# A change to a kernel

A Trainium2 kernel in raw Bass. Each change is traced through the code before it is run; then its result is given, and at the end why.

## The inputs

From the reference program:

~~~python
D_MODEL = 1024
BATCH = 1
SEQ = 256
DEPTH = 2
HEAD_DIM = 64
A_HEADS = D_MODEL // 256
B_HEADS = D_MODEL // 256
C_HEADS = D_MODEL // 128
A_WIDTH = A_HEADS * HEAD_DIM
B_WIDTH = B_HEADS * HEAD_DIM
C_WIDTH = C_HEADS * HEAD_DIM
D_MIX = A_WIDTH + B_WIDTH + C_WIDTH
CHUNK = 128
LN_EPS = 1e-5
RW_DECAY_LORA = 64
RW_A_LORA = 64
RW_GATE_LORA = 128
GN_EPS = 64e-5
C_KV_GROUPS = 2
C_Q_PER_GROUP = C_HEADS // C_KV_GROUPS
C_KV_WIDTH = C_KV_GROUPS * HEAD_DIM
CMP_BLOCK = 32
CMP_STRIDE = 16
CMP_HIDDEN = 2 * HEAD_DIM
SLC_BLOCK = 64
SLC_TOPK = 16
WINDOW = 512
Q_BLOCK = 128
NEG_INF = -1e30
FORCE = 1e4
ROPE_THETA = 500000.0
ROPE_DIM = HEAD_DIM // 4
D_FF = 2816
N_EXPERTS = 8
TOP_K = 2
PLE_DIM = 256
RMS_EPS = 1e-6
N_DENSE = (DEPTH + 1) // 2
N_MOE = DEPTH // 2
A_SIZES = (A_WIDTH, A_WIDTH)
B_SIZES = (B_WIDTH, B_WIDTH, B_WIDTH, RW_DECAY_LORA, RW_A_LORA, RW_GATE_LORA)
C_SIZES = (C_WIDTH,) + (C_KV_WIDTH,) * 6 + (3 * C_HEADS,)
A_COLS = 2 * A_WIDTH
NA_HEADS = 8
def setup_inputs(seed=0):
    out = dict(first_inputs(seed))
    for name, value in second_inputs(seed + 1).items():
        if name != "x":
            out[name + "_2"] = value
    return out
def setup_inputs(seed=0):
    import zlib
    import numpy as np
    out = dict(_drawn_inputs(seed))
    spreads = {}
    factors = {'b_gate_2': 8.0,
     'final_g_2': 7.627,
     'na_rpb_2': 12.928,
     'diff_lambda_2': 5.977,
     'diff_subln_g_2': 4.792,
     'gqa_sink_2': 8.0,
     'router_b': 3.525}
    for name, (base, spread) in spreads.items():
        noise = np.random.default_rng([zlib.crc32(name.encode()), seed]).standard_normal(out[name].shape)
        drawn = base * np.exp(spread * noise) if base else spread * noise
        out[name] = __import__('jax').numpy.asarray(drawn.astype(out[name].dtype))
    for name, factor in factors.items():
        out[name] = (out[name] * factor).astype(out[name].dtype)
    return out
~~~

## The kernel

This version passes the check below. Parts that the changes do not touch are left out, as marked.

~~~python
from contextlib import ExitStack
import math
import numpy as np
import concourse.bass as bass
from concourse import mybir
F32 = mybir.dt.float32
F32R = mybir.dt.float32r
I32 = mybir.dt.int32
ACT = mybir.ActivationFunctionType
ALU = mybir.AluOpType
AX = mybir.AxisListType
P = 128
DM = 1024
SEQ = 256
NBLK = SEQ // P
KT = DM // P
HD = 64
# ... lines 18 to 28 left out
RC = 64
NRC = SEQ // RC
# ... lines 31 to 44 left out
        self.sem, self.base, self.step = ctx.enter_context(nc.semaphore(name)), 0, step
# ... lines 46 to 49 left out
class Steps:
    def __init__(self, counter, names):
        self.counter, self.base, self.names, self.at = counter, counter.base, list(names), 0
        counter.advance(len(self.names))
    def mark(self, name):
        assert self.names[self.at] == name, (self.names[self.at], name)
        self.at += 1
        return self.counter.sem, 1
    def __call__(self, name):
        return self.counter.sem, self.base + self.names.index(name) + 1
# ... lines 60 to 135 left out
        first, last = self.range[name]
# ... lines 137 to 162 left out
        self.bank = [self.psum[:, 512 * i:512 * (i + 1)] for i in range(8)]
        sig = lambda name, step=1: Signal(nc, ctx, name, step)
        self.pe_step, self.act_step, self.dve_step = sig("pe_step"), sig("act_step"), sig("dve_step")
        self.dve_chain, self.act_chain = sig("dve_chain"), sig("act_chain")
        self.pool_step, self.pool_chain = sig("pool_step"), sig("pool_chain")
        self.product, self.act_stored, self.dve_stored = sig("product"), sig("act_stored"), sig("dve_stored")
# ... lines 169 to 181 left out
        self.rope_step, self.bias_step = sig("rope_step"), sig("bias_step")
# ... lines 183 to 185 left out
    def sb(self, name, shape, dt=F32):
        return self.ctx.enter_context(self.nc.sbuf_tensor(name, shape, dt))
# ... lines 188 to 192 left out
    def c(self, name):
        at, rows, width = CONST_AT[name]
        if at < KEPT_W:
            return self.const[0:rows, at:at + width]
        return self.const1[0:rows, at - KEPT_W:at - KEPT_W + width]
# ... lines 198 to 201 left out
    K.n_sums = n_parts
# ... lines 203 to 215 left out
    at = 0
# ... lines 217 to 279 left out
def write_scratch(K, T, sp):
    arg = K.arg
    sp.wait_ge(*K.bias_step(2))
    sp.dma_start(arg["bias_scratch"], T.bias_rows[:, :]).then_inc(K.scratch_io.sem, 16)
# ... lines 284 to 289 left out
class NormTurn:
    def __init__(self, K, ctx, gain_at, cols, banks, parts=None):
        self.K, self.banks, self.parts, self.n_sums = K, banks, parts, K.n_sums
        self.gain = lambda kt: cols[:, gain_at + kt:gain_at + kt + 1]
        self.stat = K.tmp(ctx, "norm_stat", [P, 3, NBLK])
        self.diag = K.tmp(ctx, "norm_diag", [P, NBLK, P])
    def out(self, kt):
        at = SEQ if self.banks[kt] in self.banks[0:kt] else 0
        return self.K.bank[self.banks[kt]][:, at:at + SEQ]
    def sum(self, v):
        K = self.K
        K.nc.vector.tensor_reduce(self.stat[:, 0, :], K.sums[:, :, 0:self.n_sums], AX.X, ALU.add).then_inc(K.norm_summed.sem, 1)
    def root(self, a):
        K = self.K
        a.wait_ge(*K.norm_summed(1))
        K.nc.scalar.activation(self.stat[:, 1, :], self.stat[:, 0, :], ACT.Sqrt, bias=K.eps[:, 0:1],
                               scale=1.0 / DM).then_inc(K.norm_root.sem, 1)
    def scales(self, v):
        K = self.K
# ... lines 309 to 311 left out
            K.nc.vector.tensor_scalar(self.diag[:, blk, :], K.c("ident"), self.stat[:, 2, blk:blk + 1], None,
                                      ALU.mult).then_inc(K.norm_diag.sem, 1)
    def turn(self, t, kt):
        K = self.K
# ... lines 316 to 324 left out
    def high(self, a, kt):
        K = self.K
        a.wait_ge(*K.norm_turned(kt + 1))
        K.nc.scalar.activation(self.parts[0][:, kt, :], self.out(kt), ACT.Copy, scale=self.gain(kt)).then_inc(K.norm_high.sem, 1)
    def low(self, v, kt):
        K = self.K
# ... lines 331 to 333 left out
    def whole(self, a, kt):
        K = self.K
        a.wait_ge(*K.norm_turned(kt + 1))
        K.nc.scalar.activation(K.hnT[:, kt, :], self.out(kt), ACT.Copy, scale=self.gain(kt)).then_inc(K.norm_low.sem, 1)
# ... lines 338 to 340 left out
        K = self.K
# ... lines 342 to 345 left out
def norm_rows_stage(K, rows, gain, at_sync):
    nc = K.nc
    ctx = ExitStack()
    with ctx:
        stat = K.tmp(ctx, "stat", [P, 3, NBLK])
# ... lines 351 to 354 left out
        with nc.Block() as block:
# ... lines 356 to 360 left out
            def _(a):
                a.wait_ge(*dve("sums"))
                nc.scalar.activation(stat[:, 2, :], stat[:, 1, :], ACT.Sqrt, bias=K.eps[:, 0:1],
                                     scale=1.0 / DM).then_inc(*act.mark("root"))
# ... lines 365 to 368 left out
            def _(v):
                nc.vector.tensor_reduce(stat[:, 1, :], K.sums[:, :, 0:K.n_sums], AX.X, ALU.add).then_inc(*dve.mark("sums"))
# ... lines 371 to 402 left out
    def __init__(self, K, ctx, name, used, slots=2, widths=None, tiles=None, places=None):
        self.K, self.used, self.widths, self.tiles = K, used, widths or {}, tiles or {}
# ... lines 405 to 651 left out
class Block1Tensors:
    def __init__(self, K, ctx):
        sb = lambda name, shape, dt=F32: ctx.enter_context(K.nc.sbuf_tensor(name, shape, dt))
        self.params = sb("layer_params", [P, PARAMS_W])
        at, view = 0, {}
# ... lines 657 to 671 left out
        self.table = sb("bias_table", [32, 12])
        self.bias_rows = sb("bias_rows", [12, 512])
    def new_mixer(self, K, ctx):
        sb = lambda name, shape: K.tmp(ctx, name, shape)
# ... lines 676 to 681 left out
        self.cmp_hidden = sb("cmp_hidden", [P, 2, 2 * NCMP])
        self.kcT = sb("kcT", [P, 2, SEQ])
# ... lines 684 to 689 stand in the diff
            out.append((self.pos_i[:, :], row_to_all(arg["positions"], 0, SEQ)))
        return out
def rope_programs(K, T, turns):
# ... lines 693 to 699 left out
    dve = Steps(K.rope_step, ["sin_in", "cos_in"])
    def by_vector(v):
        L = lambda ins: link(v, K.dve_chain, ins)
# ... lines 703 to 720 left out
def quad(par):
    return slice(par * HD, (par + 1) * HD)
PARITIES = range(2)
NORM_BANKS = (4, 5, 6, 7, 2, 3, 4, 5)
BLOCK1_JOBS = ["z3", "z1", "z0", "z2", "u", "v", "kv", "q0", "q1", "ks", "rope0", "kw", "rope1", "gates", "mix", "rope2", "rope3",
# ... lines 726 to 732 left out
def project_stage(K, T, name, layer):
    nc, W = K.nc, K.weights
    first, _ = W.range[name]
    first_layer = layer == 0
# ... lines 737 to 740 left out
    by_dve = ["q0", "q1", "rope0", "kw", "rope1", "mix", "rope2", "rope3"]
    zb_tile = {"z0": 0, "z1": 2, "z2": 4, "z3": 6}
    q_tile = {"q0": 0, "q1": 2}
    rope_tile = {"rope0": 0, "rope1": 2, "rope2": 4, "rope3": 6}
    def stored(n):
        return K.act_stored(by_act.index(n) + 1) if n in by_act else K.dve_stored(by_dve.index(n) + 1)
    def made(n):
        return K.product(job[n] + 1)
    bank_of = lambda n: K.bank[5 + job[n] % 3]
    ctx = ExitStack()
    with ctx:
        sb = lambda n, shape: K.tmp(ctx, n, shape)
        held = [K.ring_buf[:, (first + HELD_AT + n) % SLOTS, :] for n in range(N_HELD)]
        kcT = T.kcT
        hn = hn_parts(K, ctx)
        norm = NormTurn(K, ctx, vec_at(VEC1, "g_mix", layer), K.cols1, BLOCK1_NORM_BANKS, hn)
# ... lines 757 to 766 stand in the diff
        rT, AT, vT, BT = (z[:, 2 * j:2 * j + 2, :] for j in range(4))
        Wd, g_rows, KdT, bonusT = (two_of(held[1], n) for n in range(4))
# ... lines 769 to 771 left out
        V, B = (zb_flat[:, at:at + 512].rearrange("p (c n) -> p c n", n=P) for at in (1024, 1536))
        Y = B
# ... lines 774 to 776 left out
        kk, sq = two_of(held[2], 2), two_of(held[2], 3)
        low_gate = AkT[:, :, :].rearrange("p c n -> p (c n)")
# ... lines 779 to 785 stand in the diff
        two = lambda bank, b=SEQ: bank[:, 0:2 * b].rearrange("p (a b) -> p a b", b=b)
        by_chunk = lambda t: t.rearrange("p a (b n) -> p (a b) n", n=P)
        per_m = lambda t: t.rearrange("p (m d) -> p m d", d=HD)
        all_m = lambda t: t.rearrange("p c (t d) -> p (c t) d", d=HD)
        mat = lambda t, m: t.rearrange("p c n -> p (c n)")[:, m * HD:(m + 1) * HD]
        of_half = lambda h: range(4 * h, 4 * h + 4)
        ident = lambda par: K.c("ident")[quad(par), quad(par)]
        x_at = lambda m, t: XX[:, m // 4, t, (m % 4) * HD:(m % 4 + 1) * HD]
        level_at = lambda i, m: NL[:, i % 3, m // 4, (m % 4) * HD:(m % 4 + 1) * HD]
        chunks, halves, levels, last_level = range(NRC), range(2), range(1, NLEV), NLEV - 1
        bank = K.bank
        rows_of = {"V": (vT, V[:, :, :], 3), "B": (BT, B[:, :, :], 4), "Kd": (KdT, Kd[:, :, :], 4)}
        pairs_of = {"NT": (BT, AT, 0), "AkT": (KdT, AT, 1), "RbT": (BT, rT, 4), "RkT": (KdT, rT, 4)}
        pe = Steps(K.pe_step, ["decay", "a", "g", "norms", "V", "NT", "AkT", "bonus", ("N0", 0), ("N0", 1)]
                   + [step for i in levels for step in [("NX", i, 0), ("NX", i, 1)]
                      + {1: ["B"], 2: ["Kd"], 3: ["RbT"], 4: ["RkT"], 5: ["Z"]}[i] + [("XNX", i, 0), ("XNX", i, 1)]]
                   + [(n, c) for c in chunks for n in ("rhs", "U", "S", "Y") if (n, c) not in (("rhs", 0), ("S", NRC - 1))])
        act = Steps(K.act_step, ["tanh", "gate", "sig", "a", "g", "root", "W", "Wi", "Wp", "V", "NT", "bonus"]
                    + [("NX", 1, 0), ("NX", 1, 1), "B", ("NX", 2, 0), ("NX", 2, 1), "Kd", "gm_root", ("NX", 3, 0), ("NX", 3, 1),
                       ("NX", 4, 0), ("NX", 4, 1), ("NX", 5, 0), ("NX", 5, 1), "Z"] + [("U", c) for c in chunks] + ["gn_root"])
        dve = Steps(K.dve_step, ["low", "gate", "squares", "run", "run_prev", "clamped", "v", "inputs", ("mask", 0), "AkT",
                                 ("X", 1, 0), ("X", 1, 1), ("X", 2, 0), ("X", 2, 1), "gm_var", ("X", 3, 0), ("X", 3, 1), "RbT",
                                 "v_normed", ("X", 4, 0), ("X", 4, 1), "RkT", ("X", 5, 0), ("X", 5, 1), ("X", 6, 0), ("X", 6, 1)]
                    + [(n, c) for c in chunks for n in ("rhs", "S") if (n, c) != ("S", NRC - 1)] + ["gn_var"])
        pool = Steps(K.pool_step, [("mask", i) for i in levels] + ["shift_ready"])
        with nc.Block() as block:
            @block.sync
            def _(sp):
# ... lines 814 to 816 left out
                sp.wait_ge(*stored("kv"))
# ... lines 818 to 823 left out
                for n, tile, there in (("ks", 4, K.ks_moved), ("kw", 6, K.kw_moved)):
                    sp.wait_ge(*stored(n))
# ... lines 826 to 830 left out
            def _(t):
                mm = nc.tensor.matmul
                def take_bank(n):
                    if job[n] >= 3:
                        t.wait_ge(*stored(jobs[job[n] - 3]))
# ... lines 836 to 895 left out
                def norms():
                    t.wait_ge(*dve("squares"))
                    mm(bank[4][:, :], K.c("per_head"), sq.rearrange("p a b -> p (a b)"), start=True, stop=True).then_inc(*pe.mark("norms"))
# ... lines 899 to 914 left out
                def level_left(i):
                    t.wait_ge(*pool(("mask", i)))
                    if i == 1:
                        t.wait_ge(*act("NT"))
                        t.wait_ge(*dve("AkT"))
# ... lines 920 to 948 left out
                def rotate(n):
                    out, at = take_bank(n), rope_tile[n]
                    if at < 4:
                        t.wait_ge(*stored("q0" if at == 0 else "q1"))
                    else:
                        t.wait_ge(*(K.ks_moved if at == 4 else K.kw_moved)(2))
                        t.wait_ge(*stored("ks" if at == 4 else "kw"))
                    mm(out[:, :], K.c("rotate"), T.qT[:, at:at + 2, :].rearrange("p a b -> p (a b)"),
                       start=True, stop=True).then_inc(K.product.sem, 1)
                def compress_part(k):
                    which, at = divmod(k, 4)
                    if k == 0:
                        take_bank("compress")
                        t.wait_ge(*K.moved(8))
                    src = W.range[f"compress{layer}"][0] + N_HELD + which
                    if at == 0:
                        t.wait_ge(*W.arrived(src))
                    w = W.slab(src, P)
                    out = bank_of("compress")[:, which * 3 * NCMP:(which + 1) * 3 * NCMP].rearrange("p (g n) -> p g n", g=3)
                    for j in range(4 * at, 4 * at + 4):
                        last = mm(out, w[:, j, :], T.cmp_in[:, which, :, 2 * j:2 * j + CMP_STRIDE * (NCMP - 1) + 1:CMP_STRIDE],
                                  start=(j == 0), stop=(j == 15))
                    if k == 7:
                        last.then_inc(K.product.sem, 1)
# ... lines 973 to 975 left out
                s_out = lambda tile, par: bank[2][quad(par), tile * HD:(tile + 1) * HD]
                def chunk_rhs(c):
                    t.wait_ge(*dve(("S", c - 1)))
                    for tile, par, m in heads(c):
                        last = mm(bank[0][quad(par), tile * HD:(tile + 1) * HD], AT[quad(par), tile, in_chunk(c)],
                                  S_[quad(par), c % 2, tile, :], start=True, stop=True)
                    last.then_inc(*pe.mark(("rhs", c)))
                def chunk_solve(c):
                    t.wait_ge(*dve(("rhs", c)))
                    for tile, par, m in heads(c):
                        last = mm(bank[1][quad(par), tile * HD:(tile + 1) * HD], x_at(m, 1)[quad(par)], rhs[quad(par), tile, :],
                                  start=True, stop=True)
                    last.then_inc(*pe.mark(("U", c)))
                def chunk_out(c):
                    t.wait_ge(*act(("U", c)))
                    if c < NRC - 1:
                        for tile, par, m in heads(c):
                            mm(s_out(tile, par), mat(Kd, m)[quad(par)], mat(V, m)[quad(par)], start=True, stop=False,
                               skip_group_check=True)
                            last = mm(s_out(tile, par), mat(B, m)[quad(par)], U[quad(par), c % 2, tile, :], start=False, stop=True,
                                      skip_group_check=True)
                        last.then_inc(*pe.mark(("S", c)))
                    for tile, par, m in heads(c):
                        mm(y_out(m, par), mat(RkT, m)[quad(par)], mat(V, m)[quad(par)], start=True, stop=False, skip_group_check=True)
                        if c:
                            mm(y_out(m, par), rT[quad(par), tile, in_chunk(c)], S_[quad(par), c % 2, tile, :],
                               start=False, stop=False, skip_group_check=True)
                        last = mm(y_out(m, par), mat(RbT, m)[quad(par)], U[quad(par), c % 2, tile, :], start=False, stop=True,
                                  skip_group_check=True)
                    last.then_inc(*pe.mark(("Y", c)))
# ... lines 1006 to 1014 left out
                norms()
# ... lines 1016 to 1021 stand in the diff
                dense("v", 1)
                dense("kv", 0)
                dense("kv", 1)
                dense("q0", 0)
# ... lines 1026 to 1031 stand in the diff
                dense("q1", 0)
                level_left(1)
# ... lines 1034 to 1040 left out
                turn_rows("Kd")
# ... lines 1042 to 1046 left out
                t.wait_ge(*act("Kd"))
# ... lines 1048 to 1058 left out
                rotate("rope2")
                level_left(5)
                t.wait_ge(*dve("RkT"))
                for m in range(2 * NRC):
                    for par in PARITIES:
                        last = mm(bank[4][quad(par), m * HD:(m + 1) * HD], mat(AkT, m)[quad(par)], mat(V, m)[quad(par)],
                                  start=True, stop=True)
                last.then_inc(*pe.mark("Z"))
                rotate("rope3")
                level_right(5)
                compress_part(0)
                t.wait_ge(*dve(("X", NLEV, 0)))
                t.wait_ge(*dve(("X", NLEV, 1)))
                chunk_solve(0)
# ... lines 1073 to 1095 stand in the diff
                def store(n):
                    a.wait_ge(*made(n))
                    src = bank_of(n)
                    if n in zb_tile:
                        ins = copy(T.zb[:, zb_tile[n]:zb_tile[n] + 2, 1:SEQ + 1], two(src))
                    elif n in ("u", "v"):
                        ins = nc.scalar.activation((T.uT if n == "u" else T.v)[:, :, :], two(src), ACT.Gelu_apprx_tanh)
                    elif n == "kv":
                        ins = copy(kcT[:, :, :], two(src))
                    elif n == "ks":
                        copy(T.qT[:, 4, :], src[:, 0:SEQ])
                        ins = copy(T.vrows[:, 0, :, :], two(src[:, SEQ:2 * SEQ], P))
                    elif n == "gates":
                        ins = nc.scalar.activation(T.gates[:, :, :], two(src, 24), ACT.Sigmoid)
                    else:
                        sums = src[:, 0:6 * NCMP].rearrange("p (w n) -> p w n", w=2)
                        link(a, K.act_chain, copy(by_pos[:, :], sums[:, :, 2 * NCMP]))
                        for which in range(2):
                            ins = nc.scalar.activation(T.cmp_hidden[:, which, :], sums[:, which, 0:2 * NCMP], ACT.Gelu_apprx_tanh,
                                                       bias=by_pos[:, which:which + 1])
                    ins.then_inc(K.act_stored.sem, 1)
# ... lines 1117 to 1133 left out
                store("z3")
# ... lines 1135 to 1140 left out
                if first_layer:
                    rope_by_scalar(a)
                S.high(a, 4)
                store("z0")
# ... lines 1145 to 1147 left out
                store("z2")
                a.wait_ge(*pe("g"))
                copy(g_rows, two(bank[2])).then_inc(*act.mark("g"))
                a.wait_ge(*dve("clamped"))
                nc.scalar.activation(sq, sq, ACT.Sqrt).then_inc(*act.mark("root"))
                a.wait_ge(*dve("run"))
                nc.scalar.activation(Wd, run, ACT.Exp, scale=-DECAY).then_inc(*act.mark("W"))
                nc.scalar.activation(Wi, run, ACT.Exp, scale=DECAY).then_inc(*act.mark("Wi"))
                a.wait_ge(*dve("run_prev"))
                nc.scalar.activation(Wp, run_prev, ACT.Exp, scale=-DECAY).then_inc(*act.mark("Wp"))
                S.high(a, 6)
                store("u")
                S.high(a, 7)
                copy_rows("V")
                store("v")
                S.high(a, 8)
                store("kv")
# ... lines 1165 to 1167 left out
                copy(bonus[:, :], bank[4][:, 0:2 * NRC]).then_inc(*act.mark("bonus"))
# ... lines 1169 to 1173 left out
                copy_rows("Kd")
                S.high(a, 11)
                store("ks")
                a.wait_ge(*dve("gm_var"))
                nc.scalar.activation(gm_stat[:, 2, :], gm_stat[:, 1, :], ACT.Sqrt).then_inc(*act.mark("gm_root"))
                left_parts(3)
                left_parts(4)
# ... lines 1181 to 1187 stand in the diff
                    copy(U[:, c % 2, :, :], bank[1][:, 0:P].rearrange("p (t d) -> p t d", d=HD)).then_inc(*act.mark(("U", c)))
                load_sqrt(K)
                a.wait_ge(*dve("gn_var"))
                nc.scalar.activation(stat[:, 2, :], stat[:, 1, :], ACT.Sqrt).then_inc(*act.mark("gn_root"))
                store("compress")
            @block.gpsimd
            def _(g):
                L = lambda ins: link(g, K.pool_chain, ins)
                gn = lambda i: T.gn[:, i, :].unsqueeze(1).broadcast_to([P, NRC, P])
                g.wait_ge(*K.params_in(0))
                g.wait_ge(*act("NT"))
                for i in levels:
                    if i >= 3:
                        g.wait_ge(*(pe(("NX", i - 3, 1)) if i > 3 else dve(("X", 1, 1))))
                    nc.gpsimd.tensor_tensor(NL[:, i % 3, :, :].rearrange("p h (m s) -> p (h m) s", s=RC), all_m(NT),
                                            K.c(f"level{i}").unsqueeze(1).broadcast_to([P, 2 * NRC, RC]),
                                            ALU.mult).then_inc(*pool.mark(("mask", i)))
                g.wait_ge(*act("bonus"))
                nc.gpsimd.tensor_tensor(scale[:, :, :], by_chunk(g_rows), gn(0), ALU.mult)
                L(nc.gpsimd.tensor_tensor(all_m(shift[:, :, :]), all_m(V), bonus[:, :].unsqueeze(2).broadcast_to([P, 2 * NRC, HD]), ALU.mult))
                L(nc.gpsimd.tensor_tensor(shift[:, :, :], shift[:, :, :], gn(1), ALU.add))
                nc.gpsimd.tensor_tensor(shift[:, :, :], shift[:, :, :], by_chunk(g_rows),
                                        ALU.mult).then_inc(*pool.mark("shift_ready"))
            @block.vector
            def _(v):
                L = lambda ins: link(v, K.dve_chain, ins)
                level = lambda n, count: K.c(n).unsqueeze(1).broadcast_to([P, count, RC])
                eye = lambda n: K.c("eye64").unsqueeze(1).broadcast_to([P, n, RC])
                mult = lambda out, x, y: nc.vector.tensor_tensor(out, x, y, ALU.mult)
                by_head = lambda t: t.rearrange("p b (h d) -> p (b h) d", d=HD)
                per_head = lambda s: s.unsqueeze(2).broadcast_to([P, 8, HD])
                def shift_tokens(n):
                    at = zb_tile[n]
                    v.wait_ge(*stored(n))
# ... lines 1222 to 1224 left out
                def masked(n, dst, mask):
                    b = pairs_of[n][2]
                    v.wait_ge(*pe(n))
                    return mult(all_m(dst), per_m(bank[b][:, :]), level(mask, 2 * NRC))
# ... lines 1229 to 1233 left out
                def store(n):
                    v.wait_ge(*made(n))
                    src = bank_of(n)
                    if n in q_tile:
                        ins = nc.vector.tensor_copy(T.qT[:, q_tile[n]:q_tile[n] + 2, :], two(src))
                    elif n == "kw":
                        nc.vector.tensor_copy(T.qT[:, 6, :], src[:, 0:SEQ])
                        ins = nc.vector.tensor_copy(T.vrows[:, 1, :, :], two(src[:, SEQ:2 * SEQ], P))
                    elif n == "mix":
# ... lines 1243 to 1248 stand in the diff
                        mult(rotated, two(src), over(T.sin))
                        L(mult(new, old, over(T.cos)))
                        ins = nc.vector.tensor_tensor(new, new, rotated, ALU.add)
                    ins.then_inc(K.dve_stored.sem, 1)
# ... lines 1253 to 1257 left out
                nc.vector.tensor_copy(T.cmp_in[:, :, 2, 0:32:2], K.cols1[:, pos:pos + 16].unsqueeze(1).broadcast_to([P, 2, 16]))
# ... lines 1259 to 1264 left out
                if first_layer:
# ... lines 1266 to 1282 left out
                nc.vector.tensor_scalar(sq, two(bank[4]), 1e-24, None, ALU.max).then_inc(*dve.mark("clamped"))
# ... lines 1284 to 1288 left out
                L(last)
                L(nc.vector.scalar_tensor_tensor(KdT, KdT, 1.0, k, ALU.add, ALU.mult))
# ... lines 1291 to 1296 stand in the diff
                L(mult(a_rate, kk, a_rate))
                S.low(v, 7)
# ... lines 1299 to 1305 left out
                mult(NL[:, 0, :, :].rearrange("p h (m s) -> p (h m) s", s=RC), per_m(bank[0][:, :]),
                     level("level0", 2 * NRC)).then_inc(*dve.mark(("mask", 0)))
                masked("AkT", AkT[:, :, :], "before").then_inc(*dve.mark("AkT"))
# ... lines 1309 to 1315 left out
                store("q0")
                S.low(v, 9)
                v.wait_ge(*stored("v"))
                mult(T.wsT[:, :, :], T.wsT[:, :, :], K.c("upto").unsqueeze(1).broadcast_to([P, RH, P]))
                L(nc.vector.tensor_reduce(gm_stat[:, 0, :], by_head(T.v[:, :, :]), AX.X, ALU.add))
                L(nc.vector.tensor_scalar(gm_stat[:, 0, :], gm_stat[:, 0, :], 1.0 / HD, None, ALU.mult))
                store("q1")
# ... lines 1323 to 1326 left out
                L(mult(gm_sq[:, :, :], cen[:, :, :], cen[:, :, :]))
                L(nc.vector.tensor_reduce(gm_stat[:, 1, :], by_head(gm_sq[:, :, :]), AX.X, ALU.add))
# ... lines 1329 to 1332 left out
                store("rope0")
                masked("RbT", RbT, "until").then_inc(*dve.mark("RbT"))
                v.wait_ge(*act("gm_root"))
                L(nc.vector.reciprocal(gm_stat[:, 0, :], gm_stat[:, 2, :]))
                L(mult(by_head(cen[:, :, :]), by_head(cen[:, :, :]), per_head(gm_stat[:, 0, :])))
                every = lambda i: T.ln[:, i, :].unsqueeze(1).broadcast_to([P, NBLK, SEQ])
# ... lines 1339 to 1342 left out
                store("kw")
                masked("RkT", RkT, "until").then_inc(*dve.mark("RkT"))
                store("rope1")
                for h in halves:
                    inverse(4, h)
                store("mix")
                store("rope2")
                for h in halves:
                    inverse(5, h)
                v.wait_ge(*act("Z"))
                for c in chunks:
                    z_rows = Z[:, c, :].rearrange("p (t d) -> p t d", d=HD)
                    if c == 0:
                        ins = nc.vector.tensor_scalar(rhs[:, :, :], z_rows, -1.0, None, ALU.mult)
                    else:
                        v.wait_ge(*pe(("rhs", c)))
# ... lines 1359 to 1364 stand in the diff
                    if c:
                        for tile in range(2):
# ... lines 1367 to 1377 left out
                spread = lambda s: s.unsqueeze(2).broadcast_to([P, 2 * NRC, HD])
                v.wait_ge(*pe(("Y", NRC - 1)))
                L(nc.vector.tensor_reduce(stat[:, 0, :], per_m(bank[3][:, :]), AX.X, ALU.add))
                L(nc.vector.scalar_tensor_tensor(all_m(Y), spread(stat[:, 0, :]), -1.0 / HD, per_m(bank[3][:, :]), ALU.mult, ALU.add))
# ... lines 1382 to 1397 stand in the diff
    K.act_stored.advance(len(by_act))
    K.dve_stored.advance(len(by_dve))
# ... lines 1400 to 1413 left out
def add_product_stage(K, name, leftT, factor=1.0):
# ... lines 1415 to 1454 left out
def nsa_stage(K, T, layer):
# ... lines 1456 to 1458 left out
    U, LEAD, NP, NPT = 6 * 4, 2, 3, 6
# ... lines 1460 to 1469 left out
    Y = T.zb.rearrange("p a b -> p (a b)")[:, 1536:2048].rearrange("p (c n) -> p c n", n=P)
    ctx = ExitStack()
    with ctx:
        sb = lambda nm, shape: K.tmp(ctx, nm, shape)
        kcmp, vcmp = sb("kcmp", [P, 2, NCMP]), sb("vcmp", [NCMP, 2, HD])
        logit, prob, probT = sb("logit", [P, 2, 2, SEQ]), sb("prob", [P, NP, 2, SEQ]), sb("probT", [P, NPT, 4, P])
        negmax, total, coef = (sb(n, [P, U, 2]) for n in ("negmax", "total", "coef"))
# ... lines 1477 to 1483 stand in the diff
            g, nk = pair_of(u) // 2, keys_of(u)
            if kind_of(u) == COMPRESSED:
# ... lines 1486 to 1489 left out
        def bias_of(u):
            nk = keys_of(u)
            if kind_of(u) == COMPRESSED:
                return K.c("cmp_mask")[:, blk_of(u) * 16:blk_of(u) * 16 + NCMP].unsqueeze(1).broadcast_to([P, 2, NCMP])
            return K.c("later_key")[:, SEQ - nk:].unsqueeze(1).broadcast_to([P, 2, nk])
# ... lines 1495 to 1502 left out
        def turned_at(u, j, kb, buf):
            rows = min(P, keys_of(u) - kb * P)
            col = 2 * j + kb
# ... lines 1506 to 1512 stand in the diff
                W.stream(sp, f"compress{layer}", lambda n: K.product(0))
                W.stream(sp, name, lambda n: K.product(n + 1) if n < 3 else K.down_half(2 * NBLK))
            @block.tensor
            def _(t):
                mm = nc.tensor.matmul
                def scores(u):
# ... lines 1519 to 1522 left out
                    for j in range(2):
                        last = mm(score_banks[:, j, 0:keys_of(u)], query_of(u, j), key_of(u, j), start=True, stop=True)
                    last.then_inc(sc.sem, 1)
                def turn(u):
# ... lines 1527 to 1531 left out
                    for j in range(2):
                        for kb in range(blocks_of(u)):
                            last = nc.tensor.transpose(turned_at(u, j, kb, turned_bank),
                                                       prob[:, u % NP, j, kb * P:min((kb + 1) * P, keys_of(u))], K.c("ident"))
                    last.then_inc(tu.sem, 1)
                def values(g):
# ... lines 1538 to 1541 left out
                    else:
                        t.wait_ge(*dve("yb"))
                    for j in range(2):
                        terms = [(u, kb) for u in members for kb in range(blocks_of(u))]
                        for n, (u, kb) in enumerate(terms):
                            last = mm(value_bank[j * HD:(j + 1) * HD, 0:P], value_of(u, kb), turned_at(u, j, kb, probT),
                                      start=(n == 0), stop=(n == len(terms) - 1))
                    last.then_inc(pv.sem, 1)
                def out_product(n):
# ... lines 1551 to 1553 left out
                    if n == 8:
                        t.wait_ge(*dve("yb"))
# ... lines 1556 to 1558 left out
                    last = mm(K.bank[2 * blk + part][:, :], T.yT[:, kt, rows_of(blk)], w[:, kt % 2, part * 512:(part + 1) * 512],
                              start=(kt == 0), stop=(kt == KT - 1))
                    if kt == KT - 1:
# ... lines 1562 to 1567 stand in the diff
                for g in range(2):
# ... lines 1569 to 1588 stand in the diff
                for n in range(N_OUT - 4, N_OUT):
                    out_product(n)
            @block.vector
            def _(v):
# ... lines 1593 to 1601 left out
                def normalize(u):
                    v.wait_ge(*ex(u + 1))
                    L(nc.vector.reciprocal(coef[:, u, :], total[:, u, :]))
# ... lines 1605 to 1611 left out
                            ins = nc.vector.tensor_scalar(p, p, c, None, ALU.mult)
                    ins.then_inc(nm_.sem, 1)
# ... lines 1614 to 1620 stand in the diff
                        normalize(s - 1)
                for blk in range(NBLK):
# ... lines 1623 to 1627 left out
            def _(a):
# ... lines 1629 to 1646 left out
                def store_values(g):
                    a.wait_ge(*pv(g + 1))
                    copy(T.yT[:, 4 + g // 2, rows_of(g % 2)], value_bank[:, 0:P]).then_inc(ou.sem, 1)
# ... lines 1650 to 1653 left out
                for s in range(1, U + LEAD + 2):
                    if s < U:
                        exps(s)
                    if 0 <= s - LEAD < U:
                        store_turned(s - LEAD)
                    u = s - LEAD - 1
                    if 0 <= u < U and u % 3 == 2:
# ... lines 1661 to 1687 left out
def moe_stage(K, T, layer):
    nc, arg = K.nc, K.arg
    ctx = ExitStack()
    with ctx:
# ... lines 1692 to 1699 left out
        table = K.tmp(ctx, "item_table", [1, 32], I32)
# ... lines 1701 to 1706 left out
        sb = lambda name, shape: K.tmp(ctx, name, shape)
# ... lines 1708 to 1794 left out
        sb = lambda name, shape, dt=F32: K.tmp(ctx, name, shape, dt)
# ... lines 1796 to 1862 left out
                        last = nc.tensor.transpose(K.bank[4][:, j * P:(j + 1) * P], hidden[:, j * P:(j + 1) * P], K.c("ident"))
# ... lines 1864 to 1903 left out
                                last = nc.tensor.transpose(BACK[:, blk * P:(blk + 1) * P], weighed[:, blk, :], K.c("ident"))
# ... lines 1905 to 2128 left out
        sb = lambda name, shape, dt=F32: K.tmp(ctx, name, shape, dt)
# ... lines 2130 to 2166 left out
def mixer_stage(K, T, name, layer):
# ... lines 2168 to 2176 left out
    NP, NPT, NS = 2, 2, 8
    NA, DIFF, WINDOW = range(3)
    blocks = range(NBLK)
    at = lambda blk: slice(blk * P, (blk + 1) * P)
# ... lines 2181 to 2185 left out
    with ctx:
        sb = lambda n, shape, dt=F32: K.tmp(ctx, n, shape, dt)
# ... lines 2188 to 2196 left out
        yb, diff_sq = T.v[:, :, 0:512], T.v[:, :, 512:1024]
# ... lines 2198 to 2202 left out
        turned_bank, value_bank = K.bank[6], K.bank[7]
# ... lines 2204 to 2206 left out
        def stored(i):
            return K.act_stored(by_act.index(i) + 1) if i in by_act else K.dve_stored(by_dve.index(i) + 1)
# ... lines 2209 to 2246 left out
        with nc.Block() as block:
            @block.sync
            def _(sp):
# ... lines 2250 to 2254 left out
                sp.wait_ge(*stored(N_PROJECT - 1))
# ... lines 2256 to 2261 left out
            def _(t):
                mm = nc.tensor.matmul
# ... lines 2264 to 2273 left out
                def dense(i, half):
                    kind, b, n = jobs[i]
                    bank = dense_bank(i)
                    if half == 0 and i >= 4:
                        t.wait_ge(*stored(i - 4))
# ... lines 2279 to 2303 left out
                def scores(u):
                    if u % 8 == 0:
                        for i in ((2, 3), (8, 9), (13, 14))[kind_of(u)]:
                            t.wait_ge(*stored(i))
# ... lines 2308 to 2324 left out
                def values(u):
                    if u % 8 == 0:
                        for i in ((4, 5), (10, 11), (14,))[kind_of(u)]:
                            t.wait_ge(*stored(i))
# ... lines 2329 to 2374 left out
            def _(a):
# ... lines 2376 to 2384 left out
                def store(i):
                    if i not in by_act:
                        return
                    kind, b, c = jobs[i]
                    a.wait_ge(*K.product(i + 1))
                    if kind != "gate":
                        copy_out(i, copy).then_inc(K.act_stored.sem, 1)
                        return
                    m = 4 * b + c
                    if m >= 3:
                        a.wait_ge(*stored(JOB_AT["branch", (m - 3) // 4, (m - 3) % 4]))
                    for j in range(2):
                        col = b * KT + 2 * c + j
                        last = nc.scalar.activation(gate[:, m % 3, j, :], dense_bank(i)[:, j * SEQ:(j + 1) * SEQ], ACT.Tanh,
                                                    bias=half_bias[:, col:col + 1], scale=0.5)
                    last.then_inc(K.act_stored.sem, 1)
# ... lines 2401 to 2416 left out
                def store_values(u):
                    a.wait_ge(*pv(u + 1))
                    if kind_of(u) == DIFF:
                        copy(yb[:, blk_of(u), at(pair_of(u))], value_bank[:, 0:P]).then_inc(ou.sem, 1)
                    elif kind_of(u) == WINDOW:
                        copy(yc[:, pair_of(u), at(blk_of(u))], value_bank[:, 0:P]).then_inc(ou.sem, 1)
                    else:
                        copy(T.y_parts[0][:, pair_of(u), at(blk_of(u))], value_bank[:, 0:P]).then_inc(K.value_high.sem, 1)
# ... lines 2425 to 2462 left out
            def _(v):
# ... lines 2464 to 2469 left out
                def store(i):
                    if i not in by_dve:
                        return
                    kind, b, c = jobs[i]
                    v.wait_ge(*K.product(i + 1))
                    if kind != "branch":
                        copy_out(i, nc.vector.tensor_copy).then_inc(K.dve_stored.sem, 1)
                        return
                    m = 4 * b + c
                    v.wait_ge(*stored(JOB_AT["gate", b, c]))
                    out = T.mergedT[:, 2 * c:2 * c + 2, :]
                    dst = gate[:, m % 3, :, :] if b else out
                    ins = nc.vector.scalar_tensor_tensor(dst, gate[:, m % 3, :, :], 1.0, halves(dense_bank(i)), ALU.add, ALU.mult)
                    if b:
                        L(ins)
                        ins = nc.vector.tensor_tensor(out, out, dst, ALU.add)
                    ins.then_inc(K.dve_stored.sem, 1)
# ... lines 2487 to 2516 left out
                def value_low(u):
# ... lines 2518 to 2521 left out
                    nc.vector.tensor_tensor(lo, value_bank[:, 0:P], as_f(hi), ALU.subtract).then_inc(ou.sem, 1)
                def diff_squares(u):
                    v.wait_ge(*ou(u))
                    nc.vector.tensor_tensor(diff_sq, yb, yb, ALU.mult).then_inc(*dve.mark("squares"))
# ... lines 2526 to 2529 left out
                def diff_scale():
                    v.wait_ge(*act("root"))
                    L(nc.vector.reciprocal(diff_sq, diff_sq))
                    nc.vector.tensor_tensor(yb, yb, diff_sq, ALU.mult).then_inc(*dve.mark("diff_scaled"))
# ... lines 2534 to 2605 left out
def row_norm_stage(K, gain, again):
    nc = K.nc
    ctx = ExitStack()
    with ctx:
        g = K.tmp(ctx, "gain_rows", [P, DM])
        stat = K.tmp(ctx, "row_stat", [P, 3, NBLK])
# ... lines 2612 to 2614 left out
        with nc.Block() as block:
# ... lines 2616 to 2619 left out
            def _(a):
                a.wait_ge(*dve("sums"))
                nc.scalar.activation(stat[:, 2, :], stat[:, 1, :], ACT.Sqrt, bias=K.eps[:, 0:1],
                                     scale=1.0 / DM).then_inc(*act.mark("root"))
# ... lines 2624 to 2627 left out
            def _(v):
                nc.vector.tensor_reduce(stat[:, 1, :], K.sums[:, :, 0:n_sums], AX.X, ALU.add).then_inc(*dve.mark("sums"))
# ... lines 2630 to 2665 left out
        K = Core(nc, ctx, arg)
# ... lines 2667 to 2675 left out
    K.const1 = K.tmp(tensors, "shape_consts1", [P, CONST_W - KEPT_W])
    T = Block1Tensors(K, tensors)
# ... lines 2678 to 2742 left out
        at, rows, width = CONST_AT[name]
        consts[0:rows, at:at + width] = value
    arrays["in_shape_consts"] = consts
    for name, table in (("cols1", VEC1), ("cols2", VEC2)):
# ... lines 2747 to 2757 left out
~~~

## The check

Each version is built for the chip and then run in the instruction-level simulator with its race detector on. The run must end, and the outputs must be finite and agree with the reference within bounds. A version can fail by a data race, a semaphore race, a deadlock, NaN or inf, wrong values, a read of memory that it has not written, or a refusal by the build. The simulator fills memory that was never written with NaN and refuses most reads of bytes that still belong to an earlier tile.

## Change 1, to the kernel above

~~~diff
--- before.py
+++ after.py
@@ -684,6 +684,8 @@
         self.cmp_in = sb("cmp_in", [P, 2, 3, SEQ])
         self.vrows = sb("vrows", [P, 2, NBLK, P])
         self.gates = sb("gates", [P, NBLK, 24])
+        self.y_scale, self.y_shift = sb("y_scale", [P, NRC, P]), sb("y_shift", [P, NRC, P])
+        self.gn_stat = sb("gn_stat", [P, 3, 2 * NRC])
     def loads(self, arg, l):
         out = [(self.params[:, :], arg["params"][l]), (self.bs[:, :], row_to_all(arg["gm_bs"], l * RH * P, RH * P, 1))]
         if l == 0:
@@ -757,10 +759,11 @@
         S = SplitSlabs(K, ctx, name, used=lambda n: made(DENSE_JOBS[n]), widths={11: 24}, places=[place_of(n) for n in range(12)])
         cen, gm_sq, gm_stat = sb("gm_cen", [P, NBLK, SEQ]), sb("gm_sq", [P, NBLK, SEQ]), sb("gm_stat", [P, 3, 8])
         NL = sb("N_level", [P, 3, 2, SEQ])
-        AkT, Z, Kd, scale, shift = (sb(n, [P, NRC, P]) for n in ("AkT", "Z", "Kd", "y_scale", "y_shift"))
+        AkT, Z, Kd = (sb(n, [P, NRC, P]) for n in ("AkT", "Z", "Kd"))
+        scale, shift, stat = T.y_scale, T.y_shift, T.gn_stat
         bonus, S_, Sdecayed = sb("bonus", [P, 2 * NRC]), sb("state", [P, 2, 2, HD]), sb("state_decayed", [P, 2, HD])
         rhs, U = sb("solve_rhs", [P, 2, HD]), sb("U", [P, 2, 2, HD])
-        stat, by_pos = sb("gn_stat", [P, 3, 2 * NRC]), sb("position_part", [P, 2])
+        by_pos = sb("position_part", [P, 2])
         two_of = lambda t, n: t[:, 512 * n:512 * (n + 1)].rearrange("p (a b) -> p a b", b=SEQ)
         rows_in = lambda t, n: t[:, 512 * n:512 * (n + 1)].rearrange("p (c n) -> p c n", n=P)
         z = held[0].rearrange("p (a b) -> p a b", b=SEQ)
@@ -779,7 +782,7 @@
         low, gate_in = low_gate[0:HD, 0:SEQ], low_gate[:, SEQ:2 * SEQ]
         run_prev, gn_sq = sig, NX
         turns = shift[:, 0:2, :].rearrange("p c n -> p (c n)")
-        rotated = Z[:, :, :].rearrange("p (a b) n -> p a (b n)", a=2)
+        rotated = gm_sq[:, :, :]
         rope_by_vector, rope_by_scalar = rope_programs(K, T, turns) if first_layer else (None, None)
         col = lambda n, j: K.cols1[:, vec_at(VEC1, n, layer) + j:vec_at(VEC1, n, layer) + j + 1]
         pos = vec_at(VEC1, "nsa_cmp_pos", layer)
@@ -1016,6 +1019,9 @@
                 dense("z2", 1)
                 dense("u", 0)
                 dense("u", 1)
+                if first_layer:
+                    t.wait_ge(*dve("clamped"))
+                    mm(bank[4][0:12, :], T.table[:, :], K.c("bucket"), start=True, stop=True).then_inc(K.bias_step.sem, 1)
                 dense("v", 0)
                 t.wait_ge(*dve("v"))
                 turn_rows("V")
@@ -1026,6 +1032,8 @@
                 t.wait_ge(*dve("inputs"))
                 products("NT")
                 products("AkT")
+                if first_layer:
+                    t.wait_ge(*K.bias_step(2))
                 bonus_sums()
                 dense("q0", 1)
                 first_inverse()
@@ -1073,23 +1081,18 @@
                 compress_part(1)
                 chunk_out(0)
                 chunk_rhs(1)
+                chunk_solve(1)
                 compress_part(2)
-                chunk_solve(1)
-                compress_part(3)
                 chunk_out(1)
                 chunk_rhs(2)
-                compress_part(4)
                 chunk_solve(2)
-                compress_part(5)
+                compress_part(3)
                 chunk_out(2)
                 chunk_rhs(3)
-                compress_part(6)
                 chunk_solve(3)
                 chunk_out(3)
-                compress_part(7)
-                if first_layer:
-                    t.wait_ge(*stored("rope2"))
-                    mm(bank_of("rope2")[0:12, :], T.table[:, :], K.c("bucket"), start=True, stop=True).then_inc(K.bias_step.sem, 1)
+                for k in range(4, 8):
+                    compress_part(k)
             @block.scalar
             def _(a):
                 copy = lambda out, src: nc.scalar.activation(out, src, ACT.Copy)
@@ -1181,7 +1184,6 @@
                 store("gates")
                 left_parts(5)
                 a.wait_ge(*pe("Z"))
-                a.wait_ge(*stored("rope2"))
                 copy(Z[:, :, :], bank[4][:, :].rearrange("p (c n) -> p c n", n=P)).then_inc(*act.mark("Z"))
                 for c in chunks:
                     a.wait_ge(*pe(("U", c)))
@@ -1243,6 +1245,8 @@
                         ins = mult(T.yT[:, 0:2, :], T.uT[:, :, :], two(src))
                     else:
                         at = rope_tile[n]
+                        if at:
+                            v.wait_ge(*stored(f"rope{at // 2 - 1}"))
                         over = lambda table: table[:, :].unsqueeze(1).broadcast_to([P, 2, SEQ])
                         old = T.qT[:, at:at + 2, :]
                         new = T.qr[:, at:at + 2, :] if at < 4 else old
@@ -1291,6 +1295,9 @@
                 for j in range(2):
                     nc.vector.scalar_tensor_tensor(bonusT[:, j, :], rT[:, j, :], col("rw_r_k", j), KdT[:, j, :], ALU.mult, ALU.mult)
                 S.low(v, 6)
+                if first_layer:
+                    v.wait_ge(*K.bias_step(1))
+                    nc.vector.tensor_tensor(T.bias_rows[:, :], bank[4][0:12, :], K.c("rel_mask"), ALU.add).then_inc(K.bias_step.sem, 1)
                 v.wait_ge(*act("root"))
                 L(nc.vector.reciprocal(sq, sq))
                 L(mult(kk, kk, sq))
@@ -1359,6 +1366,8 @@
                         ins = nc.vector.scalar_tensor_tensor(rhs[:, :, :], bank[0][:, 0:P].rearrange("p (t d) -> p t d", d=HD), -1.0,
                                                              z_rows, ALU.mult, ALU.subtract)
                     ins.then_inc(*dve.mark(("rhs", c)))
+                    if c == 0:
+                        store("rope3")
                     if c == NRC - 1:
                         break
                     decay = lambda tile: Wd[:, tile, (c + 1) * RC - 1:(c + 1) * RC]
@@ -1382,16 +1391,6 @@
                 L(mult(gn_sq, Y, Y))
                 L(nc.vector.tensor_reduce(stat[:, 1, :], all_m(gn_sq), AX.X, ALU.add))
                 nc.vector.tensor_scalar(stat[:, 1, :], stat[:, 1, :], 1.0 / HD, GN_EPS, ALU.mult, ALU.add).then_inc(*dve.mark("gn_var"))
-                v.wait_ge(*pool("shift_ready"))
-                L(mult(Y, Y, scale[:, :, :]))
-                store("rope3")
-                v.wait_ge(*act("gn_root"))
-                L(nc.vector.reciprocal(stat[:, 0, :], stat[:, 2, :]))
-                L(mult(all_m(Y), all_m(Y), spread(stat[:, 0, :])))
-                nc.vector.tensor_tensor(Y, Y, shift[:, :, :], ALU.add)
-                if first_layer:
-                    v.wait_ge(*K.bias_step(1))
-                    nc.vector.tensor_tensor(T.bias_rows[:, :], bank_of("rope2")[0:12, :], K.c("rel_mask"), ALU.add).then_inc(K.bias_step.sem, 1)
     S.done()
     norm.done()
     K.product.advance(len(jobs))
@@ -1477,7 +1476,7 @@
         hid = T.cmp_hidden
         pe = Steps(K.pe_step, ["compressed", "y_turned"])
         act = Steps(K.act_step, ["kcmp", "vcmp"])
-        dve = Steps(K.dve_step, ["yb"])
+        dve = Steps(K.dve_step, ["y", "yb"])
         turned_bank, value_bank = K.bank[6], K.bank[7]
         score_banks = K.psum[:, 4 * 512:6 * 512].rearrange("p (j n) -> p j n", n=512)
         def key_of(u, j):
@@ -1506,7 +1505,7 @@
             return buf[0:rows, col * P:(col + 1) * P] if buf is not probT else probT[0:rows, u % NPT, col, :]
         N_OUT = 4 * KT
         def out_until(s):
-            return min(N_OUT - 4, 28 * s // (U + LEAD))
+            return min(3 + s, 8 if s < 4 else 16 if s < 9 else 20 if s < 15 else 24 if s < 21 else 28)
         with nc.Block() as block:
             @block.sync
             def _(sp):
@@ -1562,6 +1561,15 @@
                         last.then_inc(K.down_half.sem, 1)
                     elif n % 8 == 7:
                         last.then_inc(K.product.sem, 1)
+                def turn_y():
+                    t.wait_ge(*dve("y"))
+                    for m in range(2 * NRC):
+                        for par in PARITIES:
+                            c, tile = divmod(m, 2)
+                            last = mm(value_bank[quad(par), tile * SEQ + c * RC:tile * SEQ + (c + 1) * RC],
+                                      Y.rearrange("p c n -> p (c n)")[quad(par), m * HD:(m + 1) * HD],
+                                      K.c("ident")[quad(par), quad(par)], start=True, stop=True)
+                    last.then_inc(*pe.mark("y_turned"))
                 scores(0)
                 for side in range(2):
                     mm(turned_bank[side * HD:(side + 1) * HD, 0:2 * NCMP], T.cmp_w2[:, 0, :], hid[:, 0, :], start=True, stop=True)
@@ -1569,20 +1577,15 @@
                     last = mm(turned_bank[0:NCMP, P + g * HD:P + (g + 1) * HD], hid[:, 1, g * NCMP:(g + 1) * NCMP], T.cmp_w2[:, 1, :],
                               start=True, stop=True)
                 last.then_inc(*pe.mark("compressed"))
-                for m in range(2 * NRC):
-                    for par in PARITIES:
-                        c, tile = divmod(m, 2)
-                        last = mm(value_bank[quad(par), tile * SEQ + c * RC:tile * SEQ + (c + 1) * RC],
-                                  Y.rearrange("p c n -> p (c n)")[quad(par), m * HD:(m + 1) * HD],
-                                  K.c("ident")[quad(par), quad(par)], start=True, stop=True)
-                last.then_inc(*pe.mark("y_turned"))
                 for s in range(1, U + LEAD + 1):
                     if s < U:
                         scores(s)
                     if 0 <= s - LEAD < U:
                         turn(s - LEAD)
-                    for n in range(out_until(s - 1), out_until(s)):
+                    for n in range(out_until(s - 1) if s > 1 else 0, out_until(s)):
                         out_product(n)
+                    if s == 1:
+                        turn_y()
                     u = s - LEAD - 1
                     if u >= 0 and u % 3 == 2:
                         values(group_of(u))
@@ -1614,7 +1617,14 @@
                 for s in range(U + 1):
                     if s < U:
                         logits(s)
-                    if s == 1:
+                    if s == 0:
+                        stat = T.gn_stat
+                        all_m = lambda t: t.rearrange("p c (t d) -> p (c t) d", d=HD)
+                        L(nc.vector.tensor_tensor(Y, Y, T.y_scale[:, :, :], ALU.mult))
+                        L(nc.vector.reciprocal(stat[:, 0, :], stat[:, 2, :]))
+                        L(nc.vector.tensor_tensor(all_m(Y), all_m(Y), stat[:, 0, :].unsqueeze(2).broadcast_to([P, 2 * NRC, HD]), ALU.mult))
+                        nc.vector.tensor_tensor(Y, Y, T.y_shift[:, :, :], ALU.add).then_inc(*dve.mark("y"))
+                    if s == 2:
                         v.wait_ge(*pe("y_turned"))
                         nc.vector.tensor_copy(T.yT[:, 2:4, :], value_bank[:, :].rearrange("p (a b) -> p a b", b=SEQ)).then_inc(*dve.mark("yb"))
                     if s >= 1:
~~~

### Trace

1. The hunks, in order.
 - `new_mixer`: adds `T.y_scale`, `T.y_shift` [P,4,128] and `T.gn_stat` [P,3,8].
 - Project setup: `scale, shift, stat` become those T tensors. `AkT, Z, Kd` stay local.
 - `rotated` moves from `Z` to `gm_sq`.
 - PE after `dense("u", 1)`: the bias matmul now goes to bank 4, behind `clamped`.
 - PE before `bonus_sums()`: adds `bias_step(2)`.
 - PE chunk tail: compress parts are reordered and the old bias matmul on `bank_of("rope2")` is removed.
 - ACT: the `stored("rope2")` wait before the Z copy is removed.
 - DVE rope store: adds a wait on the previous rope.
 - DVE: the bias add moves up to after `S.low(v, 6)`.
 - DVE: `store("rope3")` moves into trip c == 0.
 - DVE: the tail after `gn_var` is removed.
 - nsa: `dve` steps become y, yb; there is a new `out_until`, a `turn_y` at s == 1, the Y finish on DVE at s == 0, and the yb copy at s == 2.

2. New tensors. Each of `y_scale` and `y_shift` takes 4*128*4 = 2048 bytes per partition and `gn_stat` 96. Project merely moves them; nsa carries about 4 KiB more. The total of nsa cannot be formed from the printed lines. The names match: `T.y_scale`, `T.y_shift` and `T.gn_stat` are set in `new_mixer` beside `T.cmp_in` and `T.gates`. `turns` still aliases `shift[:, 0:2, :]`. The Pool writes to `shift` still follow `act("bonus")`, which is after ACT's `rope_by_scalar` in queue order, so that alias keeps its order.

3. `rotated = gm_sq[:, :, :]` is [P,2,256], equal to `two(src)`. Could a rope write hit `gm_sq` while it is in use? The printed uses are `L(mult(gm_sq...))` and the linked `tensor_reduce` of it, both on DVE and both before `store("rope0")`. Between ropes, `at` = 2, 4, 6 gives `at // 2 - 1` = 0, 1, 2, so each rope waits for the completion of the preceding rope's final add, which reads `rotated`. That closes the write-after-read. The waits are on DVE counts 3, 5 and 7 of `by_dve`, each produced earlier in the same queue, so none can block.

4. Removed ACT wait. It protected `Z` from rope2's use of it as scratch. No rope names `Z` now, and ACT still waits `pe("Z")` before it reads bank 4. DVE still waits `act("Z")` before it reads `Z`. Closed.

5. Bias in bank 4, writing side. `norms()` writes bank 4 and DVE reads it in `tensor_scalar(sq, two(bank[4]), ...)`, which marks `clamped`. PE waits for that mark. The next printed writer of bank 4 is the bonus group: ACT copies `bank[4][:, 0:2 * NRC]`, and PE waits `bias_step(2)` before `bonus_sums()`. Between them come V in bank 3, NT in bank 0, AkT in bank 1 and dense work in banks 5 to 7. The Skill's PSUM page makes a shared bank and quadrant an error between two engines; here each handover of bank 4 has a wait.

6. Bias, reading side and deadlock. DVE reads `bank[4][0:12, :]` with one SBUF operand, `K.c("rel_mask")`, which is legal. PE's wait for `clamped` precedes the DVE wait for `bias_step(1)` in the DVE queue, so the two cannot circle. `S.low(v, 6)` stands between; it follows ACT's `S.high(a, 6)`, for which ACT needs `pe("g")`, `clamped`, `run` and `run_prev`. DVE marks those last three by `clamped`. If slab reuse waits for an earlier job, with two slots that is `u`, and PE issues all of `u` before the bias matmul. PE reaches `bias_step(2)` after `inputs`, which DVE marks after the bias add. No cycle.

7. Bias operands. Are `T.table` and `bucket` loaded that early? The old place stood behind Pool's `params_in(0)`; the new one stands behind `clamped`. `loads` also carries `T.pos_i` for layer 0 and `T.params`. DVE's `if first_layer:` block stands before `clamped`, and rope's sines must wait for the positions. The exact wait lines and the load of `const1` are left out; nothing printed shows a gap.

8. `store("rope3")` at c == 0. Job numbers: rope2 15, rope3 16, so banks 5 and 6; compress, if it is the next job, has 17 and bank 7. DVE needs `made("rope3")`. PE issues `rotate("rope3")` before `level_right(5)` and before the chunk work. It waits on job 13, `gates`, stored by ACT before `left_parts(5)` and Z, and on `kw` and its move. None depends on DVE past `act("Z")`. The `rhs` mark is attached before the call, and `store` keeps its own `ins`, so no increment is lost. Closed.

9. Compress order on PE: 0, solve 0, 1, then 2, 3, then 4 to 7. Parts 0 to 3 form the first accumulation, j = 0 to 15, and 4 to 7 the second, so the first stops before the second's `start` in the same bank. The chunk order remains solve 1, out 1, rhs 2, solve 2, out 2, rhs 3, solve 3, out 3, and the `mark` sequence is unchanged: rhs, U, S, Y for each chunk, without rhs for chunk 0 and without S for the last. Closed.

10. Moved Y finish. The old tail waited `pool("shift_ready")` and `act("gn_root")`; the new code in nsa has neither. Is anything ordering Pool's `shift` and ACT's root before nsa? They finish in project's Block, and nsa is another Block. The previous version had PE read `Y` at the start of nsa with no printed wait, after an unmarked DVE add as project's last write, so that boundary carried data between engines there. The builder's lines for it are not printed. Within nsa the chain is: linked multiply, linked reciprocal of `stat[:, 2, :]`, linked multiply, then the add marking `y`. The Skill's VectorE page says same-engine reads after writes need a semaphore; each dependent pair has a link before it.

11. `turn_y`. At s = 1 PE issues `scores(1)`, then products 0 to 3, then waits `dve("y")`. DVE at s = 0 runs `logits(0)`, which needs `scores(0)`, then Y. Nothing there needs PE's s = 1 work. DVE's wait for `y_turned` comes after `logits(2)`, and PE issues `scores(2)` right after `turn_y`. The marks on DVE run y, yb and on PE compressed, y_turned, matching their lists. `values(0)` at s = 5 shares bank 7 and has `t.wait_ge(*dve("yb"))` in the branch left beside an omitted condition; DVE reaches yb on trip 2. No cycle.

12. `out_until`. Products issue 0–3 at s = 1, 4 at s = 2, 7 at s = 5, 8 at s = 6, 16 at s = 14, 20 at s = 18, 24 at s = 22, 27 at s = 25; s = 26 gives 28. The last four follow the loop, so all 32 run once. Product 8 waits `yb`. Four products per kt make kt 4 begin at 16; it needs groups 0 and 1, whose `values` issue at s = 5 and 8. kt 5 at s = 18 needs groups 2 and 3, last at s = 14; kt 6 at s = 22 needs groups 4 and 5, last at s = 20; kt 7 comes after group 7 at s = 26. Any completion wait for those is thus met by earlier PE work. Banks 0 to 3 are disjoint from 4 to 7.

13. Weighing. No printed line gives a fault. What remains unseen is the Block boundary under the dropped `shift_ready` and `gn_root` waits, the load of `bucket`, and nsa's space. The riskiest new access is the bias matmul into bank 4, closed by `t.wait_ge(*dve("clamped"))` before it and `t.wait_ge(*K.bias_step(2))` after it. The forecast is that the version passes.

Verdict before the run: it passes the check (chance of passing: 82 in 100).

### Result

The version passed the check. It also gave the right result on a Trainium2 chip.

## Why change 1 passed

A near version failed with a data race:

~~~text
RaceCondition: Single-core race (core 0)
WRITE(Z_25) without proper synchronization with prior op READ(Z_25) which is DVE instruction #119, but this WRITE is only synchronized with DVE instructions through #116.
Prior Instruction I-1825 : DVE TensorScalarPtr wait:S[act_step]>=26 out=[dt.float32@solve_rhs_30_set:[[128, 128], [1, 128]]] in=[dt.float32@Z_25_set:[[512, 128], [1, 128]], -1] op0=AluOpType.mult reverse0=False op1=AluOpType.bypass reverse1=False apply_transpose=False is_tensor_scalar_addr=False is_scalar_tensor_tensor=False is_tensor_tensor_scan=False negate_second_output=False  update:S[dve_step]++1
[cut]
~~~

From that version to this one:

~~~diff
--- before.py
+++ after.py
@@ -783,5 +783,5 @@
         run_prev, gn_sq = sig, NX
         turns = shift[:, 0:2, :].rearrange("p c n -> p (c n)")
-        rotated = Z[:, :, :].rearrange("p (a b) n -> p a (b n)", a=2)
+        rotated = gm_sq[:, :, :]
         rope_by_vector, rope_by_scalar = rope_programs(K, T, turns) if first_layer else (None, None)
         col = lambda n, j: K.cols1[:, vec_at(VEC1, n, layer) + j:vec_at(VEC1, n, layer) + j + 1]
@@ -1185,5 +1185,4 @@
                 left_parts(5)
                 a.wait_ge(*pe("Z"))
-                a.wait_ge(*stored("rope2"))
                 copy(Z[:, :, :], bank[4][:, :].rearrange("p (c n) -> p c n", n=P)).then_inc(*act.mark("Z"))
                 for c in chunks:
@@ -1247,4 +1246,6 @@
                     else:
                         at = rope_tile[n]
+                        if at:
+                            v.wait_ge(*stored(f"rope{at // 2 - 1}"))
                         over = lambda table: table[:, :].unsqueeze(1).broadcast_to([P, 2, SEQ])
                         old = T.qT[:, at:at + 2, :]
~~~

The easiest place to break is the moved `store("rope3")`, now called at `c == 0` inside the chunk loop. Its first operation is `mult(rotated, two(src), over(T.sin))`. At that moment `Z` has been read only for chunk 0; chunks 1 to 3 still take `z_rows = Z[:, c, :]`. The line `rotated = gm_sq[:, :, :]` keeps that scratch write off `Z`; the other printed uses of `gm_sq` come before `store("rope0")`.

The near version kept `rotated` on `Z`. Its message names the prior read: a multiply by -1 from `Z_25` into `solve_rhs`, waiting for `act_step` 26, which is the step "Z" and so the `c == 0` trip. The unsynchronised write to `Z` is that first multiply of rope3: no other printed write to `Z` follows that read, and of the lines that differ only `rotated` takes a write off `Z`. Left to run, it would also have overwritten the rows chunks 1 to 3 need (not run).

In the kernel before the change rope3 followed `pe(("Y", NRC - 1))`, which comes after every `rhs` step. With the scratch off `Z`, ACT can drop `stored("rope2")`, and the new wait on the preceding rope orders reuse of `gm_sq`.

The rule comes from the message: a DVE write needs a completed wait that covers an earlier DVE read of the same bytes, or an explicit drain between them; queue order does not count.

The trace in hindsight. The forecast was right. Steps 3 and 4 decided it: `rotated` on `gm_sq`, ordered by `by_dve` counts 3, 5 and 7, and "No rope names `Z` now". Step 8 tested the moved rope3 for its banks and for a cycle, and never against the later reads of `Z`.

One false phrase: step 10, "an unmarked DVE add as project's last write". In the first layer the add into `T.bias_rows` followed it, marked on `bias_step`.

Steps 2, 6, 7 and 10 rested partly on left-out lines: space, the place of the `inputs` mark, the load of `bucket`, and the Block boundary. The simulator and chip runs passed with all four as they stand.

To carry over. When a store that uses borrowed scratch is moved earlier into a loop, list every later read of the scratch's owner, and check that the scratch write waits for the completion of earlier reads even on the same engine.
